# A change to a kernel

A Trainium2 kernel in raw Bass. Each change is traced through the code before it is run; then its result is given, and at the end why.

## The inputs

From the reference program:

~~~python
D_MODEL = 1024
BATCH = 1
SEQ = 512
DEPTH = 2
HEAD_DIM = 64
NSA_HEADS = 8
NSA_KV_GROUPS = 1
NSA_HPG = NSA_HEADS // NSA_KV_GROUPS
SB_HEADS = 4
SB_HEAD_DIM = 128
ROPE_THETA = 500000.0
ROT_DIM = HEAD_DIM // 4
CMP_BLOCK = 32
CMP_STRIDE = 16
CMP_HIDDEN = 256
SEL_BLOCK = 64
SEL_TOP_N = 8
WINDOW = 512
Q_BLOCK = 128
D_FF = 4 * D_MODEL
RMS_EPS = 1e-6
NSA_W = NSA_HEADS * HEAD_DIM
KV_W = NSA_KV_GROUPS * HEAD_DIM
SB_W = SB_HEADS * SB_HEAD_DIM
IN_W = NSA_W + 6 * KV_W + 3 * NSA_HEADS + 3 * SB_W + 2 * D_MODEL
GRID_W = 64
CTX_LEN = 256
N_MIXERS = 2
D_FF_2 = 4 * D_MODEL
N_MOD = 6
NORM_EPS = 1e-6
MLA_HEADS = 8
MLA_NOPE = 128
MLA_ROPE = 64
MLA_V = 128
MLA_Q_RANK = 384
MLA_KV_RANK = 256
ROPE_BASE = 10000.0
GLA_HEADS = 4
GLA_DK = D_MODEL // 2 // GLA_HEADS
GLA_DV = D_MODEL // GLA_HEADS
GLA_GATE_RANK = 16
GLA_TAU = 16.0
GLA_CHUNK = 64
_drawn_inputs = setup_inputs
def setup_inputs(seed=0):
    out = dict(first_inputs(seed))
    for name, value in second_inputs(seed + 1).items():
        if name != "x":
            out[name + "_2"] = value
    return out
def setup_inputs(seed=0):
    import zlib
    import numpy as np
    out = dict(_drawn_inputs(seed))
    spreads = {}
    factors = {'ctx_2': 2.671,
     'norm_g_2': 5.792,
     'mla_g_q_2': 8.0,
     'mla_g_kv_2': 8.0,
     'gla_b_gate_2': 6.349,
     'gla_g_o_2': 8.0}
    for name, (base, spread) in spreads.items():
        noise = np.random.default_rng([zlib.crc32(name.encode()), seed]).standard_normal(out[name].shape)
        drawn = base * np.exp(spread * noise) if base else spread * noise
        out[name] = jnp.asarray(drawn.astype(out[name].dtype))
    for name, factor in factors.items():
        out[name] = (out[name] * factor).astype(out[name].dtype)
    return out
~~~

## The kernel

This version passes the check below. Parts that the changes do not touch are left out, as marked.

~~~python
from contextlib import ExitStack, contextmanager
import numpy as np
import concourse.bass as bass
from concourse import mybir
F32 = mybir.dt.float32
F32R = mybir.dt.float32r
I32 = mybir.dt.int32
U32 = mybir.dt.uint32
ALU = mybir.AluOpType
ACT = mybir.ActivationFunctionType
AX_X = mybir.AxisListType.X
P = 128
# ... lines 13 to 22 left out
HEADS = 8
# ... lines 24 to 36 left out
U_ADA = 24
ADA_PER = U_ADA // (HEADS // 2)
# ... lines 39 to 102 left out
def split_lo(dve, k, n, width=UNIT, it=0, per=0):
    dve.wait_ge(k.w_hi, n + 1 + per * it)
    dve.tensor_tensor(k.wlo[:, n % 2, 0:width], k.raw[:, n % 2, 0:width],
                      k.whi[:, n % 2, 0:width].bitcast(F32), ALU.subtract).then_inc(k.w_lo, 1)
def unit_ready(pe, k, n, it=0, per=0):
# ... lines 108 to 135 left out
    def __init__(self, k, name, src, kt, tok, bank, it=0, sems=None):
        self.k, self.src, self.kt, self.tok, self.bank, self.it = k, src, kt, tok, bank, it
# ... lines 138 to 151 left out
    def act_all(self, act, before=None):
# ... lines 153 to 190 left out
class Normed:
    def __init__(self, k, name, norm, hi, lo, parts):
        self.k, self.norm, self.hi, self.lo, self.parts = k, norm, hi, lo, parts
        self.scaled, self.hi_done, self.lo_done = [k.sem(f"{name}_{s}") for s in ("scaled", "hi_done", "lo_done")]
    def dve(self, dve):
# ... lines 196 to 198 left out
        def lo(t):
            dve.wait_ge(self.hi_done, np_ * (t + 1))
            for c0, w, scale, shift in self.parts:
                src = k.sqt[:, t % 2, c0:c0 + w]
                hi = self.hi[:, t, c0:c0 + w].bitcast(F32)
                dst = self.lo[:, t, c0:c0 + w]
                if shift is None:
                    dve.tensor_tensor(dst, src, hi, ALU.subtract).then_inc(self.lo_done, 1)
                else:
                    dve.scalar_tensor_tensor(dst, src, shift[:, t:t + 1], hi, ALU.add,
                                             ALU.subtract).then_inc(self.lo_done, 1)
        for t in range(kt):
            if t >= 2:
                dve.wait_ge(self.lo_done, np_ * (t - 1))
# ... lines 213 to 216 left out
            if t >= 1:
                lo(t - 1)
        lo(kt - 1)
# ... lines 220 to 227 left out
    def pe_wait(self, pe, t):
        pe.wait_ge(self.lo_done, len(self.parts) * (t + 1))
# ... lines 230 to 437 left out
                last = pe.matmul(k.ps[:, 2048:2048 + NC], b.w2[:, 0, h, :], b.hid[:, 0, h, 0:NC], start=h == 0, stop=h == 1)
            last.then_inc(outs_ready, 1)
            pe.wait_ge(copied, 2)
            for h in range(2):
                last = pe.matmul(k.ps[0:NC, 2560:2560 + 64], b.hid[:, 1, h, 0:NC], b.w2[:, 1, h, 0:64], start=h == 0, stop=h == 1)
            last.then_inc(outs_ready, 1)
        @block.scalar
        def _(act):
            for c in range(2):
                act.wait_ge(hidden, c + 1)
                act.activation(b.hid_row[:, c, :], k.ps[0:NC, c * 512:c * 512 + 256], ACT.Gelu_apprx_tanh).then_inc(gelu, 1)
            for c in range(2):
                act.wait_ge(turned, c + 1)
                src = k.ps[:, 1024 + 512 * c:1024 + 512 * c + 2 * NCP].rearrange("p (h c) -> p h c", c=NCP)
                act.activation(b.hid[:, c, :, 0:NC], src[:, :, 0:NC], ACT.Copy).then_inc(copied, 1)
            act.wait_ge(outs_ready, 1)
            act.activation(b.kc[:, 0:NC], k.ps[:, 2048:2048 + NC], ACT.Copy)
            act.wait_ge(outs_ready, 2)
            act.activation(b.vc[0:NC, :], k.ps[0:NC, 2560:2560 + 64], ACT.Copy)
def stage_cmp_attention(nc, k, b):
    scored, masked, expd, probs, flipped, chain = (
        k.sem(f"ca_{s}") for s in ("scored", "masked", "exp", "probs", "flipped", "chain"))
    with nc.Block() as block:
        @block.tensor
        def _(pe):
            for t in range(QT):
                for h in range(HEADS):
                    r = slice(64 * (h % 2), 64 * (h % 2) + 64)
                    a = t * 512 + 2048 * (h % 2) + h // 2 * NCP
                    last = pe.matmul(k.ps[:, a:a + NC], b.q[r, h // 2, t * P:(t + 1) * P], b.kc[r, 0:NC],
                                     start=True, stop=True)
                last.then_inc(scored, 1)
            for t in range(QT):
                pe.wait_ge(probs, t + 1)
                for h in range(HEADS):
                    a = t * 512 + 2048 * (h // 4) + h % 4 * P
                    last = pe.transpose(k.ps[0:NC, a:a + P], b.pc[:, t, h, 0:NC], k.c["ident"])
                last.then_inc(flipped, 1)
        @block.vector
        def _(dve):
            n = 0
            def link(ins):
                nonlocal n
                n += 1
                ins.then_inc(chain, 1)
                dve.wait_ge(chain, n)
            for t in range(QT):
                s = b.pc[:, t, :, 0:NC]
                neg = k.c["cmpneg"][:, t * NCP:t * NCP + NC].unsqueeze(1).to_broadcast([P, HEADS // 2, NC])
                vis = k.c["cmpvis"][:, t * NCP:t * NCP + NC].unsqueeze(1).to_broadcast([P, HEADS, NC])
                dve.wait_ge(scored, t + 1)
                for odd in range(2):
                    a = t * 512 + 2048 * odd
                    ps = k.ps[:, a:a + HEADS // 2 * NCP].rearrange("p (h c) -> p h c", c=NCP)[:, :, 0:NC]
                    ins = dve.tensor_tensor(b.pc[:, t, odd:HEADS:2, 0:NC], ps, neg, ALU.add)
                    link(ins)
                link(dve.tensor_reduce(b.cst[:, 0, :], s, AX_X, ALU.max))
                dve.tensor_tensor(s, s, b.cst[:, 0, :].unsqueeze(2).to_broadcast([P, HEADS, NC]),
                                  ALU.subtract).then_inc(masked, 1)
                dve.wait_ge(expd, t + 1)
                link(dve.tensor_reduce(b.cst[:, 1, :], s, AX_X, ALU.add))
                link(dve.reciprocal(b.cst[:, 2, :], b.cst[:, 1, :]))
                gate = b.gate[:, t, :].rearrange("p (h c) -> p h c", c=3)[:, :, 0]
                link(dve.tensor_tensor(b.cst[:, 3, :], b.cst[:, 2, :], gate, ALU.mult))
                link(dve.tensor_tensor(s, s, b.cst[:, 3, :].unsqueeze(2).to_broadcast([P, HEADS, NC]), ALU.mult))
                dve.tensor_tensor(s, s, vis, ALU.mult).then_inc(probs, 1)
        @block.scalar
        def _(act):
            def copy(t):
                act.wait_ge(flipped, t + 1)
                for g in range(2):
                    a = t * 512 + 2048 * g
                    act.activation(b.pct[0:NC, 4 * g:4 * g + 4, t * P:(t + 1) * P],
                                   k.ps[0:NC, a:a + 512].rearrange("p (h q) -> p h q", q=P), ACT.Copy)
            for t in range(QT):
                act.wait_ge(masked, t + 1)
                s = b.pc[:, t, :, 0:NC]
                act.activation(s, s, ACT.Exp, scale=HD ** -0.5).then_inc(expd, 1)
                if t:
                    copy(t - 1)
# ... lines 518 to 524 stand in the diff
    LINKS = 4 * U
    ada_loaded = [k.sem(f"sa_ada_loaded{i}") for i in range(3)]
    HALVES = 2 * ADA_PER
    turns = HEADS // 2
    vcols = lambda br: slice(64 * br, 64 * br + 64)
    with nc.Block() as block:
        @block.sync
        def _(sp):
            def load(n, slot):
                sp.dma_start(b.ada_raw[:, slot, :], ada(n)).then_inc(ada_loaded[slot], 16)
            for n in range(3):
                load(n, n)
            with sp.Fori(0, turns - 1) as it:
                for j in range(HALVES):
                    sp.wait_ge(s["ada_used"], HALVES * it + j + 1)
                    load(HALVES * it + j + 3, j % 3)
            for n in range(HALVES * (turns - 1) + 3, HALVES * turns):
                sp.wait_ge(s["ada_used"], n - 2)
                load(n, n % 3)
# ... lines 544 to 553 stand in the diff
                def scores(u):
                    h, t = u // QT, u % QT
                    w = (t + 1) * P
                    r = slice(64 * h, 64 * h + 64)
                    if u == 0:
                        pe.wait_ge(s["staged"], 2 * it + 1)
                    pe.wait_ge(s["expd"], U * it + max(u - 1, 0))
                    for br in range(2):
                        a = (u % 2) * 1024 + br * 512
                        last = pe.matmul(k.ps[:, a:a + w], b.qst[r, t * P:(t + 1) * P], b.kr[r, br, 0:w],
                                         start=True, stop=True)
                    last.then_inc(s["scored"], 1)
                def flips(u):
                    t = u % QT
                    pe.wait_ge(s["scaled"], U * it + u + 1)
                    pe.wait_ge(s["copied_a"], U * it + u)
                    pe.wait_ge(s["copied_v"], U * it + u)
                    for br in range(2):
                        for j in range(t + 1):
                            a = 2048 + br * 512 + j * P
                            last = pe.transpose(k.ps[:, a:a + P], b.p[:, u % 2, br, j * P:(j + 1) * P], k.c["ident"])
                    last.then_inc(s["flipped"], 1)
                def values(u):
                    h, t = u // QT, u % QT
                    rows = slice(64 * h, 64 * h + 64)
                    out = k.ps[rows, 3072 + t * P:3072 + (t + 1) * P]
                    if u == 0:
                        pe.wait_ge(s["lo_done"], it)
                        pe.wait_ge(s["staged"], 2 * it + 2)
                    pe.matmul(out, b.vc[0:NC, :], b.pcst[:, h, t * P:(t + 1) * P], start=True, stop=False)
                    pe.wait_ge(s["copied_a"], U * it + u + 1)
                    pe.wait_ge(s["copied_v"], U * it + u + 1)
                    for br in range(2):
                        for j in range(t + 1):
                            last = pe.matmul(out, b.v[:, j, vcols(br)], b.pt[:, u % 2, br, j * P:(j + 1) * P],
                                             start=False, stop=br == 1 and j == t)
                    last.then_inc(s["summed"], 1)
                def modulation(j):
# ... lines 592 to 598 stand in the diff
                            pe.matmul(out, k.cv_parts[:, kt, :], b.ada_hi[:, n % 2, cols], start=kt == 0, stop=False)
                            last = pe.matmul(out, k.cv_parts[:, kt, :], b.ada_lo[:, n % 3, cols], start=False, stop=kt == KT - 1)
                        last.then_inc(s["ada_used"], 1)
                def turn_rows(j):
                    pe.wait_ge(s["ada_rows"], ADA_PER * it + j + 1)
                    for m in range(2):
                        c = 3840 + 4 * j + 2 * m
                        last = pe.matmul(k.ps[:, c:c + 2], b.ada_row[:, j % 2, m * P:(m + 1) * P], k.c["pairs"][0:4, 0:2],
                                         start=True, stop=True)
                    last.then_inc(s["ada_turned"], 1)
                scores(0)
                scores(1)
                flips(0)
                for u in range(U):
                    if u + 2 < U:
                        scores(u + 2)
                    values(u)
                    if 1 <= u <= ADA_PER:
                        turn_rows(u - 1)
                    if u < ADA_PER:
                        modulation(u)
                    if u + 1 < U:
                        flips(u + 1)
        @block.vector
        def _(dve):
            with dve.Fori(0, HEADS // 2) as it:
                n = 0
                def link(ins):
                    nonlocal n
                    n += 1
                    ins.then_inc(s["chain"], 1)
                    dve.wait_ge(s["chain"], LINKS * it + n)
                def top(u):
                    t = u % QT
                    w = (t + 1) * P
                    dve.wait_ge(s["scored"], U * it + u + 1)
                    a = (u % 2) * 1024
                    both = k.ps[:, a:a + 1024].rearrange("p (b w) -> p b w", b=2)
                    diag = both[:, :, t * P:w]
                    link(dve.tensor_tensor(diag, diag, k.c["causal"].unsqueeze(1).to_broadcast([P, 2, P]), ALU.add))
                    link(dve.tensor_reduce(b.sst[:, u % 2, 0, :], both[:, :, 0:w], AX_X, ALU.max))
                    dve.tensor_scalar(b.sst[:, u % 2, 1, :], b.sst[:, u % 2, 0, :], -(HD ** -0.5), None,
                                      ALU.mult).then_inc(s["maxed"], 1)
                def scale(u):
                    h, t = u // QT, u % QT
                    w = (t + 1) * P
                    dve.wait_ge(s["expd"], U * it + u + 1)
                    link(dve.reciprocal(b.sst[:, u % 2, 3, :], b.sst[:, u % 2, 2, :]))
                    gate = b.gate[:, t, bass.ds(6 * it + 3 * h + 1, 2)]
                    link(dve.tensor_tensor(b.sst[:, u % 2, 4, :], b.sst[:, u % 2, 3, :], gate, ALU.mult))
                    for br in range(2):
                        last = dve.tensor_scalar(b.p[:, u % 2, br, 0:w], b.p[:, u % 2, br, 0:w],
                                                 b.sst[:, u % 2, 4, br:br + 1], None, ALU.mult)
                    last.then_inc(s["scaled"], 1)
                def copy(u):
                    w = (u % QT + 1) * P
                    dve.wait_ge(s["flipped"], U * it + u + 1)
# ... lines 656 to 661 stand in the diff
                for u in range(U):
                    copy(u)
                    if u + 1 < U:
# ... lines 665 to 670 stand in the diff
                assert n == LINKS
        @block.scalar
        def _(act):
            with act.Fori(0, HEADS // 2) as it:
                def exps(u):
                    w = (u % QT + 1) * P
                    act.wait_ge(s["maxed"], U * it + u + 1)
                    if u >= 2:
                        act.wait_ge(s["flipped"], U * it + u - 1)
                    for br in range(2):
                        a = (u % 2) * 1024 + br * 512
                        last = act.activation(b.p[:, u % 2, br, 0:w], k.ps[:, a:a + w], ACT.Exp,
                                              bias=b.sst[:, u % 2, 1, br:br + 1], scale=HD ** -0.5,
                                              accum_out=b.sst[:, u % 2, 2, br:br + 1])
                    last.then_inc(s["expd"], 1)
                def copy(u):
                    w = (u % QT + 1) * P
                    act.wait_ge(s["flipped"], U * it + u + 1)
                    if u >= 2:
                        act.wait_ge(s["summed"], U * it + u - 1)
                    act.activation(b.pt[:, u % 2, 0, 0:w], k.ps[:, 2048:2048 + w], ACT.Copy).then_inc(s["copied_a"], 1)
                act.wait_ge(s["scored"], U * it)
                act.activation(b.qst, b.qr[:, it, :], ACT.Copy).then_inc(s["staged"], 1)
                act.wait_ge(s["summed"], U * it)
                act.activation(b.pcst, b.pct[0:NC, bass.ds(2 * it, 2), :], ACT.Copy).then_inc(s["staged"], 1)
                exps(0)
                exps(1)
                def rows(j):
                    act.wait_ge(s["ada_used"], HALVES * it + 2 * j + 2)
                    if j >= 2:
                        act.wait_ge(s["ada_turned"], ADA_PER * it + j - 1)
                    act.activation(b.ada_row[:, j % 2, :], k.ps[0:4, 3584:3840], ACT.Copy).then_inc(s["ada_rows"], 1)
                def hi(j):
                    act.wait_ge(ada_loaded[j % 3], 16 * (j // 3 + 1) + 16 * (HALVES // 3) * it)
                    if j >= 2:
                        act.wait_ge(s["ada_used"], HALVES * it + j - 1)
                    act.activation(b.ada_hi[:, j % 2, :], b.ada_raw[:, j % 3, :], ACT.Copy).then_inc(s["ada_hi"], 1)
                hi(0)
                hi(1)
                for u in range(U):
                    copy(u)
                    if u + 2 < U:
                        exps(u + 2)
                    if u < ADA_PER:
                        rows(u)
                        if u + 1 < ADA_PER:
                            hi(2 * u + 2)
                            hi(2 * u + 3)
                act.wait_ge(s["ada_turned"], ADA_PER * (it + 1))
                act.activation(k.mod[:, bass.ds((turns * k.layer + it) * 4 * ADA_PER, 4 * ADA_PER)],
                               k.ps[:, 3840:3840 + 4 * ADA_PER], ACT.Copy).then_inc(s["ada_out"], 1)
                act.wait_ge(s["summed"], U * (it + 1))
                act.activation(b.onhi[:, it, :], k.ps[:, 3072:3584], ACT.Copy).then_inc(s["hi_done"], 1)
def stage_stick_breaking(nc, k, b):
    names = ("zeroed", "staged", "scored", "absd", "expd", "logd", "soft", "totals", "weighed", "weights", "summed", "hi_done",
             "lo_done", "chain")
    s = {n: k.sem(f"sb_{n}") for n in names}
    order = list(range(QT))[::-1]
    TOTALS = QT - 1
    LINKS = QT
    with nc.Block() as block:
        @block.gpsimd
        def _(pool):
            pool.memset(b.tot, 0.0).then_inc(s["zeroed"], 1)
            pool.wait_ge(s["zeroed"], 1)
            with pool.Fori(0, SBH) as it:
                for i, j in enumerate(order[:-1]):
                    pool.wait_ge(s["soft"], QT * it + i + 1)
                    if i:
                        pool.wait_ge(s["totals"], TOTALS * it + i)
                    pool.tensor_tensor(b.tot[:, j, j * P:SEQ], b.sp[:, j, j * P:SEQ], b.tot[:, j + 1, j * P:SEQ],
                                       ALU.add).then_inc(s["totals"], 1)
        @block.tensor
        def _(pe):
            with pe.Fori(0, SBH) as it:
                pe.wait_ge(s["staged"], 2 * it + 2)
                for j in order:
                    pe.matmul(k.ps[:, j * 512:j * 512 + SEQ - j * P], b.kst[:, j * P:(j + 1) * P],
                              b.sbq[:, it, j * P:SEQ], start=True, stop=True).then_inc(s["scored"], 1)
                for i, j in enumerate(order):
# ... lines 751 to 762 left out
                pe.wait_ge(s["lo_done"], it)
# ... lines 764 to 768 left out
        def _(dve):
            with dve.Fori(0, SBH) as it:
                n = 0
                def link(ins):
                    nonlocal n
                    n += 1
                    ins.then_inc(s["chain"], 1)
                    dve.wait_ge(s["chain"], LINKS * it + n)
# ... lines 777 to 783 left out
                dve.tensor_tensor(b.oslo[:, it, :], k.ps[:, 2048:2560], b.oshi[:, it, :].bitcast(F32),
                                  ALU.subtract).then_inc(s["lo_done"], 1)
# ... lines 786 to 809 left out
def stage_merge(nc, k, b, stream, n0):
    names = ("ready", "taken_a", "taken_v", "gates", "part", "mixed", "hi_done", "lo_done")
# ... lines 812 to 814 left out
    with nc.Block() as block:
# ... lines 816 to 871 left out
        def _(dve):
            split_lo(dve, k, n0)
            split_lo(dve, k, n0 + 1)
            def turn(it, last_turn):
                for pr in range(PAIRS):
                    base = PAIRS * it + pr
                    for u in range(3):
                        if u == 2:
# ... lines 880 to 893 left out
                            for m in range(2):
                                dve.wait_ge(s["hi_done"], 2 * base + m + 1)
                                i = 4 * it + 2 * pr + m
                                dve.tensor_tensor(b.mlo[:, i, :], b.mt[:, m, :], b.mhi[:, i, :].bitcast(F32),
                                                  ALU.subtract).then_inc(s["lo_done"], 1)
                            dve.wait_ge(s["lo_done"], 2 * base + 2)
# ... lines 900 to 939 left out
def stage_mlp(nc, k, name, stream, n0, y, hid_hi, hid_lo, tok, post, pre, last_unit):
# ... lines 941 to 949 left out
    with nc.Block() as block:
# ... lines 951 to 1014 left out
        def _(dve):
# ... lines 1016 to 1020 left out
            def group(it, first, last_group):
                for j in range(T1):
# ... lines 1023 to 1026 left out
                    dve.tensor_tensor(hid_lo[:, j, 0:tok], sq, hid_hi[:, j, 0:tok].bitcast(F32),
                                      ALU.subtract).then_inc(s["hid_lo"], 1)
# ... lines 1029 to 1062 left out
def stage_rope_tables(nc, k, b, positions, inv_freq):
    loaded, chain, sined = k.sem("rt_loaded"), k.sem("rt_chain"), k.sem("rt_sin")
# ... lines 1065 to 1068 left out
    with nc.Block() as block:
# ... lines 1070 to 1074 left out
        def _(dve):
            n = 0
            def link(ins):
                nonlocal n
                n += 1
                ins.then_inc(chain, 1)
                dve.wait_ge(chain, n)
# ... lines 1082 to 1174 left out
def stage_norm(nc, k, name, src, kt, hi, lo, scale):
    norm = Norm(k, f"{name}_n", src, kt, TOK, 5)
    normed = Normed(k, f"{name}_h", norm, hi, lo, [(0, TOK, scale, None)])
# ... lines 1178 to 1233 left out
def stage_latent_attention(nc, k, b, stream, n0):
    names = ("projected", "taken_a", "staged", "raw", "turned", "half1", "half2", "rotated", "scored", "maxed",
             "expd", "scaled", "flipped", "copied_a", "copied_v", "summed", "hi_done", "lo_done", "chain")
# ... lines 1237 to 1244 left out
    with nc.Block() as block:
# ... lines 1246 to 1259 left out
        def head(pe, hd, H, it, last_head):
# ... lines 1261 to 1288 left out
            def values(u):
                k0, w = keys(u)
                if u == 0:
                    pe.wait_ge(s["staged"], H + 1)
                    pe.wait_ge(s["lo_done"], H)
# ... lines 1294 to 1331 left out
        def head_v(dve, hd, H, it, last_head):
            n = 0
            def link(ins):
                nonlocal n
                n += 1
                ins.then_inc(s["chain"], 1)
                dve.wait_ge(s["chain"], LINKS * H + n)
# ... lines 1339 to 1370 left out
            dve.tensor_tensor(k.hlo[:, H, :], k.ps[:, 3072:3072 + TOK], k.hhi[:, H, :].bitcast(F32),
                              ALU.subtract).then_inc(s["lo_done"], 1)
# ... lines 1373 to 1429 left out
def stage_gla_heads(nc, k, b, a, stream, n0):
    names = ("small", "zeroed", "projected", "taken_q", "taken_k", "taken_v", "taken_r", "gated", "biased", "absd",
             "exp1", "logd", "ends", "decays", "tilted", "tilted_p", "attended", "masked", "flipped", "turned",
             "state_f", "state_b", "updated_f", "updated_b", "summed", "o_out", "normed", "value", "hi_done",
             "lo_done", "ready", "added", "chain")
# ... lines 1435 to 1450 left out
    with nc.Block() as block:
# ... lines 1452 to 1460 left out
        def _(pe):
            with pe.Fori(0, GH) as it:
# ... lines 1463 to 1468 left out
                pe.wait_ge(s["lo_done"], 2 * it)
# ... lines 1470 to 1539 left out
                for m in range(KT):
                    if m >= 4:
                        pe.wait_ge(s["added"], KT * it + m - 3)
                    last = dense_tile(pe, k, [k.ps[:, (m % 4) * 512:(m % 4) * 512 + 512]],
                                      unit_tiles(k, n0 + 3, 0, 2, 1024, m), b.o_hi, b.o_lo, SEQ,
                                      (lambda i: pe.wait_ge(s["lo_done"], 2 * it + i + 1)) if m == 0 else None)
# ... lines 1546 to 1554 left out
        def turn_v(dve, it, last_turn):
            norm = b.o_norm.at(it)
            n = 0
            def link(ins):
                nonlocal n
                n += 1
                ins.then_inc(s["chain"], 1)
                dve.wait_ge(s["chain"], CHAIN * it + n)
# ... lines 1563 to 1567 left out
            for d in range(2):
                dve.wait_ge(s["logd"], 2 * it + d + 1)
                link(dve.scalar_tensor_tensor(g[d], g[d], 0.0, tail[d], ALU.min, ALU.subtract))
                link(dve.tensor_tensor_scan(cum[d], b.reset, g[d], 0.0, ALU.mult, ALU.add))
                total = chunked(cum[d])[:, :, CH - 1:CH]
                if d == 0:
                    dve.tensor_tensor(chunked(tail[0]), total.to_broadcast([P, NCH, CH]), chunked(cum[0]),
                                      ALU.subtract).then_inc(s["ends"], 1)
                else:
                    link(dve.tensor_tensor(tail[1], cum[1], g[1], ALU.subtract))
                    dve.tensor_tensor(chunked(b.kt[:, 1, :]), total[:, 0:LAT].to_broadcast([P, LAT, CH]),
                                      chunked(tail[1][:, 0:SEQ]), ALU.subtract).then_inc(s["ends"], 1)
# ... lines 1580 to 1612 left out
            for t in range(2):
                dve.wait_ge(s["hi_done"], 2 * it + t + 1)
                dve.tensor_tensor(b.o_lo[:, t, :], b.of[:, t, :], b.o_hi[:, t, :].bitcast(F32),
                                  ALU.subtract).then_inc(s["lo_done"], 1)
# ... lines 1617 to 1798 left out
def first_block(nc, k, a):
# ... lines 1800 to 1821 left out
    b.ada_raw, b.ada_lo = at("ada_raw", [P, 3, UNIT // 2], F32, 121), at("ada_lo", [P, 3, UNIT // 2], F32R, 121)
    b.ada_hi, b.ada_row = at("ada_hi", [P, 2, UNIT // 2], F32R, 133), at("ada_row", [4, 2, 256], F32, 51)
# ... lines 1824 to 1858 left out
def build(nc, a):
    with ExitStack() as es:
# ... lines 1861 to 1897 left out
        with nc.Block() as block:
# ... lines 1899 to 1912 left out
            def _(dve):
                dve.wait_ge(silu, 2)
                dve.tensor_tensor(k.cv_parts[:, :, 2:4], k.cv, k.cv_parts[:, :, 0:2].bitcast(F32), ALU.subtract)
# ... lines 1916 to 1978 left out
~~~

## The check

Each version is built for the chip and then run in the instruction-level simulator with its race detector on. The run must end, and the outputs must be finite and agree with the reference within bounds. A version can fail by a data race, a semaphore race, a deadlock, NaN or inf, wrong values, a read of memory that it has not written, or a refusal by the build. The simulator fills memory that was never written with NaN and refuses most reads of bytes that still belong to an earlier tile.

## Change 1, to the kernel above

~~~diff
--- before.py
+++ after.py
@@ -518,7 +518,7 @@
             copy(QT - 1)
 def stage_causal_attention(nc, k, b, ada):
     names = ("staged", "scored", "maxed", "expd", "scaled", "flipped", "copied_a", "copied_v", "summed", "hi_done",
-             "lo_done", "chain", "ada_hi", "ada_lo", "ada_used", "ada_rows", "ada_turned",
+             "lo_done", "chain", "ada_hi", "ada_lo_v", "ada_lo_p", "ada_used", "ada_rows", "ada_turned",
              "ada_out")
     s = {n: k.sem(f"sa_{n}") for n in names}
     U = 2 * QT
@@ -544,10 +544,10 @@
         @block.gpsimd
         def _(pool):
             with pool.Fori(0, turns) as it:
-                for j in range(HALVES):
+                for j in range(1, HALVES, 2):
                     pool.wait_ge(s["ada_hi"], HALVES * it + j + 1)
                     pool.tensor_tensor(b.ada_lo[:, j % 3, :], b.ada_raw[:, j % 3, :], b.ada_hi[:, j % 2, :].bitcast(F32),
-                                       ALU.subtract).then_inc(s["ada_lo"], 1)
+                                       ALU.subtract).then_inc(s["ada_lo_p"], 1)
         @block.tensor
         def _(pe):
             with pe.Fori(0, HEADS // 2) as it:
@@ -592,7 +592,7 @@
                     if j == 0:
                         pe.wait_ge(s["ada_out"], it)
                     for n in (2 * j, 2 * j + 1):
-                        pe.wait_ge(s["ada_lo"], HALVES * it + n + 1)
+                        pe.wait_ge(s["ada_lo_p" if n % 2 else "ada_lo_v"], ADA_PER * it + j + 1)
                         for i in range(4):
                             kt, cols = 4 * (n % 2) + i, slice(i * 256, (i + 1) * 256)
                             out = k.ps[0:4, 3584:3840]
@@ -656,6 +656,11 @@
                     if u >= 2:
                         dve.wait_ge(s["summed"], U * it + u - 1)
                     dve.tensor_copy(b.pt[:, u % 2, 1, 0:w], k.ps[:, 2560:2560 + w]).then_inc(s["copied_v"], 1)
+                def lo(j):
+                    dve.wait_ge(s["ada_hi"], HALVES * it + j + 1)
+                    dve.tensor_tensor(b.ada_lo[:, j % 3, :], b.ada_raw[:, j % 3, :], b.ada_hi[:, j % 2, :].bitcast(F32),
+                                      ALU.subtract).then_inc(s["ada_lo_v"], 1)
+                lo(0)
                 top(0)
                 top(1)
                 scale(0)
@@ -665,6 +670,8 @@
                         scale(u + 1)
                     if u + 2 < U:
                         top(u + 2)
+                    if u + 1 < ADA_PER:
+                        lo(2 * u + 2)
                 dve.wait_ge(s["hi_done"], it + 1)
                 dve.tensor_tensor(b.onlo[:, it, :], k.ps[:, 3072:3584], b.onhi[:, it, :].bitcast(F32),
                                   ALU.subtract).then_inc(s["lo_done"], 1)
~~~

### Trace

**Step 1. The hunks, in order.**
- Names: `ada_lo` becomes `ada_lo_v` and `ada_lo_p`, one semaphore more.
- gpsimd: the loop takes only odd `j` and increments `ada_lo_p`. It touches `b.ada_lo[j % 3]`, `b.ada_raw[j % 3]` and `b.ada_hi[j % 2]`.
- tensor: half `n` waits on `_p` (odd) or `_v` (even) at `ADA_PER * it + j + 1`.
- vector: a new `lo(j)` waits on `ada_hi`, subtracts and increments `ada_lo_v`. `lo(0)` is issued before `top(0)`.
- vector, in the `u` loop: `lo(2 * u + 2)` follows `top(u + 2)` while `u + 1 < ADA_PER`.

**Step 2. Constants and counts.** `ADA_PER = U_ADA // (HEADS // 2)` = 24 // 4 = 6, so `HALVES` = 12. SEQ 512 over 128 rows gives QT = 4 and U = 8, and there are 4 turns. GpSimd takes j = 1, 3, 5, 7, 9, 11, which is 6 increments of `ada_lo_p` per turn. VectorE takes `lo(0)` and, for u = 0..4, `lo(2)`, `lo(4)`, `lo(6)`, `lo(8)`, `lo(10)`, again 6.
TensorE for pair j = 0 of turn 0 needs `ada_lo_v` ≥ 1 and `ada_lo_p` ≥ 1. Pair 3 of turn 1 needs 10 of each, namely 6 from turn 0 plus halves 0, 2, 4, 6 or 1, 3, 5, 7. Pair 5 of turn 3 needs 24 = 4 × 6. Each semaphore has one incrementing engine, and the thresholds match the half being read.

**Step 3. Could an `ada_lo` slot be overwritten while TensorE reads it?** Half j writes slot `j % 3`, last used by half j − 3. `lo(j)` waits for `ada_hi` ≥ 12·it + j + 1, and ScalarE's `hi(j)` for j ≥ 2 has waited `act.wait_ge(s["ada_used"], HALVES * it + j - 1)`. For j = 4 in turn 0 that is 3, so halves 0, 1 and 2 are used, and slot 1 (half 1) is free. For j = 0, 1 of a later turn, `rows(5)` of the previous turn has waited for `ada_used` ≥ 12·it on the same queue before `hi(0)`. The slots are covered.

**Step 4. Are `ada_raw` and `ada_hi` held long enough for the VectorE reader?** SP reloads slot `j % 3` only after `sp.wait_ge(s["ada_used"], HALVES * it + j + 1)`. That increment comes from TensorE's last matmul of half j, which waited for that half's own lo semaphore. `hi(j + 2)` overwrites the hi slot of half j after `ada_used` ≥ 12·it + j + 1, the same condition. Both reads have finished by then. The raw data's arrival reaches `lo(j)` through `ada_loaded`, then `hi(j)`, then `ada_hi`.

**Step 5. Operands.** The new `tensor_tensor` has two SBUF inputs and an SBUF output, from partition-0 slices printed as full 128-row tiles. These are the same access patterns GpSimd used, with fp32 views in and an F32R tile out. VectorE already writes F32R by such a subtraction in `split_lo`. The inputs start in the same quadrant, so the two-quadrant hazard does not arise. A VectorE instruction with two SBUF inputs may block GpSimd's reads for its duration, which costs time only.

**Step 6. Can `lo(0)` ever start?** The VectorE queue of turn 0 now begins:
1. `dve.wait_ge(s["ada_hi"], HALVES * it + j + 1)`, which is `ada_hi` ≥ 1.
2. the subtraction.
3. `top(0)`, which waits for `scored` ≥ 1 and ends in `.then_inc(s["maxed"], 1)`.

Who raises `ada_hi`? Only ScalarE's `hi(j)`. The ScalarE queue of turn 0, in emitted order:
1. `act.wait_ge(s["scored"], 0)`, passes, then `qst` is copied and `staged` = 1.
2. `summed` ≥ 0, passes, then `pcst` is copied and `staged` = 2.
3. `exps(0)`: `act.wait_ge(s["maxed"], U * it + u + 1)`, which is `maxed` ≥ 1.
4. `exps(1)`: `maxed` ≥ 2.
5. `hi(0)`, then `hi(1)`.

The `def rows` and `def hi` stand after `exps(1)`, and the calls `hi(0)` and `hi(1)` come after them. ScalarE therefore cannot reach `hi(0)` before `maxed` ≥ 1.

**Step 7. Is there another source of `maxed` or another way round?** `maxed` is incremented in one place, the `tensor_scalar` of `top`, on VectorE. It is created fresh by `k.sem(f"sa_{n}")` and used at turn 0 with expected value 0. VectorE is held at its first wait, so `top(0)` is not issued. The Trainium skill's account of the sequencer and queues gives ScalarE and VectorE strict FIFO queues, so neither engine jumps past its blocked instruction.
The cycle is: VectorE `lo(0)` needs `ada_hi` ≥ 1; `hi(0)` sits behind `exps(0)`; `exps(0)` needs `maxed` ≥ 1; `top(0)` sits behind `lo(0)`. Before the change GpSimd alone waited on `ada_hi`, and it had nothing that ScalarE's `exps` depended on.

**Step 8. What do the other engines do meanwhile?** SP loads three slots and stops at `ada_used` ≥ 1. TensorE issues `scores(0)` after `staged` ≥ 1, `scores(1)` with `expd` ≥ 0, and then stops in `flips(0)` at `scaled` ≥ 1. GpSimd waits for `ada_hi` ≥ 2. None of these can raise `ada_hi` or `maxed`.

**Step 9. The in-loop calls, were `lo(0)` passed.** At u = 0, `lo(2)` follows `top(2)`. It needs `hi(2)`, behind `copy(0)`, `exps(2)` (`maxed` ≥ 3, already issued) and `rows(0)` (`ada_used` ≥ 2). TensorE's `modulation(0)` needs only lo halves 0 and 1 and follows `values(0)`, whose `copied_v` ≥ 1 comes from `copy(0)`, issued earlier on VectorE. That place alone makes no cycle; at u = 4, `lo(10)` stands after `copy(4)`, `scale(5)` and `top(6)` in the same pattern.

**Step 10. Semaphore total.** One more is allocated; the total rests on lines left out and cannot be formed.

**Step 11. Weighing.** Slot reuse, counts and operands hold. The cycle of steps 6 and 7 depends on no timing and is met in turn 0 of the causal attention stage, before any wrong data could be formed. The forecast is a deadlock, with VectorE stopped at `ada_hi` ≥ 1 and ScalarE at `maxed` ≥ 1.

Verdict before the run: it deadlocks (chance of passing: 2 in 100).

### Result

The version deadlocked.

~~~text
DeadlockException: Deadlock detected!
simulate(): machine quiescent with 11 timeline(s) still parked — deadlock:
  Core 0: ACT waits for DVE, DVE waits for ACT.
  The program has branches, so an instruction said to be still to come may never run.
  Core 0: ACT is stuck at I-2481 (Activation, kernel.py:689): sa_maxed (Sem147) is 0 and must be >= 1. DVE I-2172 (TensorScalarPtr, kernel.py:640) would add 1, but comes 6 instructions after I-2156, where DVE is stuck; 7 more instructions would add to it.
  Core 0: DVE is stuck at I-2156 (TensorTensor, kernel.py:661): sa_ada_hi (Sem157) is 0 and must be >= 1. ACT I-2493 (Activation, kernel.py:714) would add 1, but comes 6 instructions after I-2481, where ACT is stuck; 11 more instructions would add to it.
  Core 0: SP is stuck at I-12286 (FusedRegOps, just before kernel.py:534): sa_ada_used (Sem160) is 0 and must be >= 1. PE I-1867 (Matmult, kernel.py:600) would add 1, but comes 18 instructions after I-1839, where PE is stuck; 11 more instructions would add to it.
  Core 0: PE is stuck at I-1839 (EventSemaphore, just before kernel.py:574): sa_scaled (Se
~~~

## Trying a fix

Steps 6 and 7 found this fault. The message parks DVE at `lo(0)` with `sa_ada_hi` 0, needing 1, and ACT at `exps(0)` with `sa_maxed` 0, needing 1. `lo(0)` must follow `top(0)` and `top(1)`, since `exps(1)` also precedes `hi(0)`.

~~~diff
--- before.py
+++ after.py
@@ -661,7 +661,7 @@
                     dve.tensor_tensor(b.ada_lo[:, j % 3, :], b.ada_raw[:, j % 3, :], b.ada_hi[:, j % 2, :].bitcast(F32),
                                       ALU.subtract).then_inc(s["ada_lo_v"], 1)
-                lo(0)
                 top(0)
                 top(1)
+                lo(0)
                 scale(0)
                 for u in range(U):
~~~

With both `maxed` increments issued first, ScalarE passes `exps(0)` and `exps(1)` and reaches `hi(0)`, which releases `lo(0)`. Later, `lo(2 * u + 2)` needs `rows(u)`, hence `modulation(u)`, whose even half was issued on VectorE one iteration earlier and whose `copied_v` precedes it. Counts stay 6 per turn, `LINKS` is unchanged and no space is added. The remaining risk lies in a race the deadlock hid or in left-out lines; success is likely. Chance of passing: 92 in 100.

The patched version passed the check.

The run confirms that moving `lo(0)` below `top(1)` cures the cycle and that no race lay behind it in the simulator; the patched version was not run on a chip. The split between VectorE and GpSimd is kept whole. Given up is `lo(0)` ahead of the two `top` calls. ScalarE offers another place: `hi(0)` waits only for `ada_loaded`, so it could be called before `exps(0)`; that order was not run.

## Why change 1 failed

The deciding rule is that an engine does not pass its own blocked instruction; the Trainium skill's TensorE page gives ScalarE and VectorE strict FIFO queues, and the code gives the order. Before the change the wait for `ada_hi` stood on GpSimd's queue, where no `top` was queued behind it. A chip would hang too (not run), because the cycle needs no particular timing.

The trace in hindsight. The forecast was right, by the real cause. The stops that step 8 gives for SP and TensorE also match the message.

Step 7 has one false aside: GpSimd "had nothing that ScalarE's `exps` depended on". `exps(3)` waits for `maxed` ≥ 4, so for `top(3)` and `scores(3)`. TensorE issues `scores(3)` after `modulation(0)`, which waited on `ada_lo`. The claim holds for `exps(0)` to `exps(2)` of turn 0, which is enough for the cycle.

Step 9's finding that the in-loop `lo` calls make no cycle is borne out in the simulator, since the patched version keeps them. The semaphore total that step 10 left open was no obstacle: the patched version keeps the added semaphore and passes.

To carry over. When work that waits on another engine's result moves onto a FIFO engine, check what that other engine must pass before it produces the result. If it first needs something queued behind the new wait, the two engines block each other.
